# A change to a kernel

A Trainium2 kernel in raw Bass. Each change is traced through the code before it is run; then its result is given, and at the end why.

## The inputs

From the reference program:

~~~python
D_MODEL = 1024
BATCH = 1
SEQ = 512
DEPTH = 2
DEC_BATCH = 8
DEC_SEQ = 4
PAST_LEN = 4096
PAGE_SIZE = 128
MIX_WIDTH = D_MODEL
H_GLA = 4
DV_GLA = (MIX_WIDTH // 2) // H_GLA
DK_GLA = DV_GLA // 2
GATE_RANK = 16
GATE_TEMP = 16.0
H_RET = 4
DK_RET = (MIX_WIDTH // 2) // H_RET
DV_RET = DK_RET
D_FF = ((8 * D_MODEL // 3 + 127) // 128) * 128
CHUNK = 64
ROPE_BASE = 10000.0
EPS = 1e-6
PROJ_SIZES = (H_GLA * DK_GLA, H_GLA * DK_GLA, H_GLA * DV_GLA, H_GLA * DV_GLA, GATE_RANK,
              H_RET * DK_RET, H_RET * DK_RET, H_RET * DV_RET, H_RET * DV_RET)
PROJ_COLS = sum(PROJ_SIZES)
kernel_name = "hymba_gla_retnet_macaron_step"
_drawn_inputs = setup_inputs
def setup_inputs(seed: int = 0) -> dict:
    key = jax.random.key(seed)
    ks = jax.random.split(key, 16)
    f = jnp.float32
    nrm = lambda k, shape, s: jax.random.normal(k, shape, f) * s
    return {
        "x_prompt": nrm(ks[0], (BATCH, SEQ, D_MODEL), 1.0),
        "x_sample": nrm(ks[1], (DEC_BATCH, DEC_SEQ, D_MODEL), 1.0),
        "state_gla": nrm(ks[2], (DEPTH, DEC_BATCH, H_GLA, DK_GLA, DV_GLA), 2.0),
        "state_ret": nrm(ks[3], (DEPTH, DEC_BATCH, H_RET, DK_RET, DV_RET), 2.0),
        "norm_g": 1.0 + nrm(ks[4], (DEPTH, 6, D_MODEL), 0.05),
        "w1_gu": nrm(ks[5], (DEPTH, D_MODEL, 2 * D_FF), D_MODEL ** -0.5),
        "w1_down": nrm(ks[6], (DEPTH, D_FF, D_MODEL), D_FF ** -0.5),
        "w2_gu": nrm(ks[7], (DEPTH, D_MODEL, 2 * D_FF), D_MODEL ** -0.5),
        "w2_down": nrm(ks[8], (DEPTH, D_FF, D_MODEL), D_FF ** -0.5),
        "w_in": nrm(ks[9], (DEPTH, D_MODEL, PROJ_COLS), D_MODEL ** -0.5),
        "w_a2": nrm(ks[10], (DEPTH, GATE_RANK, H_GLA * DK_GLA), GATE_RANK ** -0.5),
        "b_a": nrm(ks[11], (DEPTH, H_GLA * DK_GLA), 0.1),
        "gn_gla": 1.0 + nrm(ks[12], (DEPTH, H_GLA * DV_GLA), 0.05),
        "gn_ret": 1.0 + nrm(ks[13], (DEPTH, H_RET * DV_RET), 0.05),
        "w_out": nrm(ks[14], (DEPTH, MIX_WIDTH, D_MODEL), MIX_WIDTH ** -0.5),
    }
def setup_inputs(seed=0):
    import zlib
    import numpy as np
    out = dict(_drawn_inputs(seed))
    spreads = {}
    factors = {}
    for name, (base, spread) in spreads.items():
        noise = np.random.default_rng([zlib.crc32(name.encode()), seed]).standard_normal(out[name].shape)
        drawn = base * np.exp(spread * noise) if base else spread * noise
        out[name] = __import__('jax').numpy.asarray(drawn.astype(out[name].dtype))
    for name, factor in factors.items():
        out[name] = (out[name] * factor).astype(out[name].dtype)
    return out
~~~

## The kernel

This version passes the check below. Parts that the changes do not touch are left out, as marked.

~~~python
from contextlib import ExitStack
import concourse.bass as bass
from concourse import mybir
F32 = mybir.dt.float32
F32R = mybir.dt.float32r
U8 = mybir.dt.uint8
ALU = mybir.AluOpType
ACT = mybir.ActivationFunctionType
AX = mybir.AxisListType
P = 128
EPS = 1e-6
LN_EXP = "natural_log_exp_and_others"
GATE_TEMP = 16.0
SPLIT_SLOTS = 4
UNITS = 4
UNIT_KT = 8
CH = 128
# ... lines 18 to 31 left out
def trunk_kernel(nc, x_prompt, x_sample, state_gla, state_ret, norm_g, w1_gu, w1_down, w2_gu, w2_down,
# ... lines 33 to 36 left out
    TP, D = x_prompt.shape[1:]
# ... lines 38 to 48 left out
    NCH = TP // CH
# ... lines 50 to 65 left out
    RET_K = RET_Q + HR * DKR
    RET_V = RET_K + HR * DKR
    RET_G = RET_V + HR * DV
    IN_GROUPS = (("qk_a", 0), ("q_r", RET_Q), ("k_r", RET_K), ("v_a", GLA_V), ("v_r", RET_V),
                 ("g_a", GLA_G), ("g_r", RET_G))
    NIN = 1 + UNITS * len(IN_GROUPS)
    UP_GROUPS, DOWN_GROUPS, OUT_GROUPS = KF // 2, KD, KD // UNITS
    UP = (0, UP_GROUPS + DOWN_GROUPS + len(IN_GROUPS) + OUT_GROUPS)
    DOWN = (UP[0] + UP_GROUPS, UP[1] + UP_GROUPS)
    WIN = DOWN[0] + DOWN_GROUPS
    WOUT = WIN + len(IN_GROUPS)
    GROUPS = DOWN[1] + DOWN_GROUPS
    NL = len(LEVELS)
    SCAN_SLOT = 5
    STEPS = ["q", "k"] + list(range(NL))
    STEP_SLOTS = [6, 8, 10, 12, 14, 15, 16, 17, 18, 19]
    DIFF_SLOT = dict(zip(STEP_SLOTS, STEPS))
    PROD_SLOT = dict(zip(STEP_SLOTS[1:], STEPS))
    SCORE_SLOT = {t + 1: s for t, s in PROD_SLOT.items() if s not in ("q", "k")}
    SCORE_SLOT.update({21: NL, 22: NL + 1})
    TAKE_SLOT = {t + 1: n for t, n in SCORE_SLOT.items()}
    DIAG_SLOT = STEP_SLOTS[-1] + 1
    ROT0 = 1 + UNITS
    V_LAST = 5 * UNITS
    G0 = V_LAST + 1
    S = NCH
    QUADS = P // TS
    KR, KG = HR * P, QT * P
    IN_ORDER = (1, 2, 3, 0) + tuple(range(4, NIN))
    IN_BANK = [6, 0, 2, 4] + [2 * (t % 2) for t in range(4, NIN)]
# ... lines 96 to 102 stand in the diff
    BACK_BANKS = ((2, 3), (5, 7), (1, 3), (5, 7), (1, 3))
    BACK_S_AT = 6
    DELTAS_BEHIND = {1: (0, 1), 2: (2, 3), 3: (4,), 4: (5, 6), 5: (7,)}
    UPDATE_ORDER = tuple(range(HG, HA)) + tuple(range(HG))
    with ExitStack() as ctx:
        def sb(name, shape, dt=F32):
            return ctx.enter_context(nc.sbuf_tensor(name, shape, dt))
        def sem(name):
            return ctx.enter_context(nc.semaphore(name))
        def sig(name, per_layer):
            return Signal(sem(name), per_layer)
        def overlay(*tensors):
            out = []
            with ExitStack() as place:
                for name, shape, dt in tensors:
                    out.append(place.enter_context(nc.sbuf_tensor(name, shape, dt)))
            return out
        x = sb("x", [P, KD, T])
        raw = sb("raw", [P, UNITS, UNIT_KT, P])
        w_hi = sb("w_hi", [P, SPLIT_SLOTS, UNIT_KT // 2, P], F32R)
        w_lo = sb("w_lo", [P, SPLIT_SLOTS, UNIT_KT // 2, P], F32R)
        cst = sb("cst", [P, consts.shape[1]])
        msk = sb("msk", [P, masks.shape[1]], U8)
        rstd_pre = sb("rstd_pre", [P, T])
        acc = sb("acc", [P, T])
        sq = sb("sq", [P, 2, T])
        tmp = sb("tmp", [P, 2, T])
        vecs = sb("vecs", [P, NV])
        chunk_decay = sb("chunk_decay", [P, QT, NCH + NS])
        s_gla = sb("s_gla", [P, 2, 2, QT, DV])
# ... lines 133 to 137 left out
        ret_state, gla_state, v_gla_s, v_split, k_split = overlay(
            ("ret_state", [P, HR, NS, DV], F32), ("gla_state", [P, QT, NS, DV], F32),
            ("v_gla_s", [TS, HG, P], F32), ("v_split", [P, HA, P], F32R),
            ("k_split", [P, HR * P + QT * P], F32R))
# ... lines 142 to 146 left out
        x_tok, vec_rows, mask_rows = overlay(("x_tok", [P, NCH + 1, D], F32), ("vec_rows", [P, P], F32),
                                             ("mask_rows", [P, masks.shape[1]], F32))
        y_tok, = overlay(("y_tok", [P, NCH + 1, D], F32))
        (qk_a, b_cum, e_buf, k_lvl, _, q_dec, k_dec, v_t, g_t, q_r, k_r, a_gla, a_gla_s, a_ret_s,
         w_a2_sb) = overlay(
# ... lines 152 to 158 left out
            ("a_gla", [P, 2, NCH, 2, CH], F32),
# ... lines 160 to 203 left out
        tables_loaded, masks_loaded, x_loaded = sem("tables_loaded"), sem("masks_loaded"), [sem(f"x_loaded{i}") for i in range(NCH)]
# ... lines 205 to 209 left out
        split_ready = [sem(f"split_ready{i}") for i in range(SPLIT_SLOTS)]
        split_used = [sem(f"split_used{i}") for i in range(SPLIT_SLOTS)]
# ... lines 212 to 237 left out
        NSTEP = NCH + 1
        turned, v_tok_ready, k_tok_ready = sig("turned", NSTEP + 1), sig("v_tok_ready", NCH), sig("k_tok_ready", NCH)
        qd_ready, q_zeroed, q_masked = sig("qd_ready", NCH - 1), sig("q_zeroed", 1), sig("q_masked", 1)
        ret_scores, a_ret_ready = sig("ret_scores", NSTEP), sig("a_ret_ready", NSTEP)
        state_delta, state_ready = sig("state_delta", NCH), sig("state_ready", NCH)
# ... lines 243 to 248 left out
        v_high, v_low = sig("v_high", 2), sig("v_low", 2)
        v_masked, s_delta, s_updated = sig("v_masked", HA), sig("s_delta", HA), sig("s_updated", HA)
# ... lines 251 to 260 left out
        def wait(eng, signal, l, i):
            eng.wait_ge(signal.sem, signal.at(l, i))
# ... lines 263 to 301 left out
        def _(sp):
            sp.dma_start(cst[:, 0:cc["cos"][0]], consts[:, 0:cc["cos"][0]]).then_inc(loaded, 16)
            for c_ in range(NCH // 2):
                sp.dma_start(x_tok[:, c_, :], x_prompt[0, c_ * P:(c_ + 1) * P, :]).then_inc(x_loaded[c_], 16)
            def unit(g, u, rows, kt):
                sp.wait_ge(split_ready[split_slot(u, 1)], 2 * g + (u // 2 + 1))
                sp.sem_inc(units_issued, 1)
# ... lines 309 to 318 left out
                with sp.Fori(0, DOWN_GROUPS) as m:
                    k_parts(l * GROUPS + DOWN[f] + m, w_down, l, bass.ds(m * P, P), DOWN_KT)
            with sp.Fori(0, DEPTH) as l:
                ffn(l, 0, w1_gu, w1_down)
                for j, (_, col) in enumerate(IN_GROUPS):
                    for u in range(UNITS):
                        unit(l * GROUPS + (WIN + j), u, w_in[l, :, col + u * P:col + (u + 1) * P], KD)
                for j in range(OUT_GROUPS):
                    for u in range(UNITS):
                        unit(l * GROUPS + (WOUT + j), u, w_out[l, :, j * (UNITS * P) + u * P:j * (UNITS * P) + (u + 1) * P], KD)
                    if j == 0:
                        sp.wait_ge(in_read.sem, l * NIN + NIN)
                        for h in range(HR):
                            sp.dma_start(ret_state[:, h, :, :], state_ret[l, :, h].rearrange("b k v -> k b v"))\
                                .then_inc(states_loaded, 16)
                        for q in range(QT):
                            sp.dma_start(gla_state[:, q, :, :], state_gla[l, :, 2 * q:2 * q + 2]
                                         .rearrange("b p k v -> (p k) b v")).then_inc(states_loaded, 16)
                ffn(l, 1, w2_gu, w2_down)
            y_rows = y_prompt[0].rearrange("(c p) d -> p c d", p=P)
            sp.wait_ge(y_copied, 4)
            sp.dma_start(y_rows[:, 0:2, :], y_tok[:, 0:2, :]).then_inc(stored, 16)
            sp.wait_ge(y_copied, 6)
            sp.dma_start(y_rows[:, 2:4, 0:W], y_tok[:, 2:4, 0:W]).then_inc(stored, 16)
            sp.wait_ge(y_copied_dve, 2)
            sp.dma_start(y_rows[:, 2:4, W:2 * W], y_tok[:, 2:4, W:2 * W]).then_inc(stored, 16)
            sp.wait_ge(y_copied, 7)
            sp.wait_ge(y_copied_dve, 3)
            sp.dma_start(y_sample.rearrange("b t d -> (b t) d"), y_tok[0:TS, NCH, :]).then_inc(stored, 16)
            sp.wait_ge(stored, 4 * 16)
# ... lines 349 to 356 stand in the diff
                    hi, lo = weight_place(u, half, k0, n, u in keep, own.get(u))
                    pool.wait_ge(hi_split, g * (2 * UNITS) + (i + 1))
                    pool.tensor_tensor(lo, raw[:, u, k0:k0 + n, :], hi.bitcast(F32), ALU.subtract)\
                        .then_inc(split_ready[split_slot(u, half)], 1)
            def spread_sample(l):
                wait(pool, in_read, l, NIN - 1)
                for n, src, dst in ((HA, v_t, v_spread), (HR, k_r, k_spread[:, 0:HR, :]), (QT, k_dec, k_spread[:, HR:HR + QT, :])):
                    o = pool.tensor_copy(dst.rearrange("p h (o t) -> p h o t", o=QUADS),
                                         src[:, :, TP:T].rearrange("p h (o t) -> p h o t", o=1).broadcast_to([P, n, QUADS, TS]))
                o.then_inc(rows_spread.sem, 1)
            def mask_queries(l):
                pool.wait_ge(tables_loaded, 16)
                wait(pool, o_ready, l, NCH - 2)
                pool.sem_inc(mask_begun, 1)
                pool.memset(acc[:, :], 0.0)
                pool.memset(v_tok[:, 0], 0.0).then_inc(q_zeroed.sem, 1)
                wait(pool, q_zeroed, l, 0)
                q_decay = c("q_decay").rearrange("p (h b t) -> p h b t", h=HR, b=1)[:, :, :, 0:DS]
                for n, src, dst in ((QT, q_dec, q_gla_s), (HR, q_r, q_ret_s)):
                    for b0, nb in ((0, NS - 1), (NS - 1, 1)):
                        t0, at, step_ = TP + b0 * DS, b0 * (TS + DS), (TS + DS if nb > 1 else DS)
                        scale = q_decay if n == HR else ones[:, 0:n * DS].rearrange("p (h b t) -> p h b t", h=n, b=1)
                        o = pool.tensor_tensor(
                            dst[:, :, at:at + nb * step_].rearrange("p h (b t) -> p h b t", b=nb)[:, :, :, 0:DS],
                            src[:, :, t0:t0 + nb * DS].rearrange("p h (b t) -> p h b t", b=nb),
                            scale.broadcast_to([P, n, nb, DS]), ALU.mult)
                o.then_inc(q_masked.sem, 1)
            for l in range(DEPTH):
                for f in range(2):
                    group(l * GROUPS + UP[f], FULL_KT, UNIT_ORDER if l or f else PAIR_ORDER, own=THIRD_OWN)
# ... lines 387 to 403 left out
        def _(pe):
            for s in range(SPLIT_SLOTS):
                pe.sem_inc(split_used[s], 1)
            def wait_split(g, u, half):
                pe.wait_ge(split_ready[split_slot(u, half)], 2 * g + (u // 2 + 3))
# ... lines 409 to 442 left out
            def turn_others():
                pe.wait_ge(sample_loaded, 16)
                pe.wait_ge(vec_ready, 1)
                for d in range(KD):
                    mm = pe.transpose(ps[:, 1, d * TS:(d + 1) * TS], x_tok[0:TS, NCH, d * P:(d + 1) * P], ident[0:TS, 0:TS])
                mm.then_inc(x_turned, 1)
                for c_ in range(NCH // 2, NCH):
                    pe.wait_ge(x_loaded[c_], 16)
# ... lines 451 to 479 left out
            def ffn(l, f):
# ... lines 481 to 483 left out
                elif l == 0:
                    keep_clock_up(WARM_UP, 2)
# ... lines 486 to 564 left out
            def level_scores(l, n):
# ... lines 566 to 571 left out
                for c_ in range(NCH):
# ... lines 573 to 579 left out
                if m < DS:
                    wait(pe, scores_taken, l, n - 1)
                    pe.sem_inc(sample_begun, 1)
# ... lines 583 to 588 left out
            def diagonal_scores(l, sample):
                wait(pe, diag_prod, l, 0)
                wait(pe, scores_taken, l, NL if sample else NL - 1)
                pe.sem_inc(sample_begun, 1)
# ... lines 593 to 598 left out
            def turn(l, c_):
# ... lines 600 to 604 left out
                elif c_ == 1:
                    wait(pe, o_normed, l, 0)
                elif c_ == 2:
# ... lines 608 to 619 left out
            def turn_sample(l, part):
                b0 = BANK0[S]
                if part == 0:
                    wait(pe, rows_spread, l, 0)
                    wait(pe, o_normed, l, NCH - 2)
                else:
                    wait(pe, o_gated, l, NCH - 3)
                for h in range(HG):
                    pe.transpose(ps[:, b0 + part, h * P:(h + 1) * P], v_spread[:, part * HG + h, :], ident)
                for i in range(QT if part else HR):
                    mm = pe.transpose(ps[:, b0 + 2 + part, i * P:(i + 1) * P], k_spread[:, part * HR + i, :], ident)
                mm.then_inc(turned.sem, 1)
            def scores(l, c_):
                t0, n, b0 = c_ * CH, (TS if c_ == S else CH), BANK0[c_]
                if c_ == S:
                    b0 = BANK0[NCH - 1] + 1
                    wait(pe, state_ready, l, NCH - 1)
# ... lines 637 to 643 left out
                if c_ == S:
# ... lines 645 to 676 left out
            def back(l, c_):
                n = TS if c_ == S else CH
# ... lines 679 to 682 left out
                elif c_ < S:
                    wait(pe, state_ready, l, c_)
                    if c_ == NCH - 1:
                        wait(pe, a_ret_ready, l, S)
# ... lines 687 to 693 left out
            def out_sample(l, heads):
                if heads[0] == 0:
                    wait(pe, q_masked, l, 0)
                    pe.wait_ge(states_loaded, l * STATE_LOADS + STATE_LOADS)
                    pe.sem_inc(sample_begun, 1)
                    wait(pe, v_low, l, 0)
                    wait(pe, k_decayed, l, 0)
                if heads[0] == HG:
                    wait(pe, v_low, l, 1)
                    wait(pe, a_ret_ready, l, S)
                def place(h):
                    a, i = out_slot(h)
                    return ps[0:TS, BANK0[S] + 2 * a, i * DV:(i + 1) * DV]
                for h in heads:
                    pe.matmul(place(h), a_gla_s[:, h % 2, h // 2, :] if h < HG else a_ret_s[:, h - HG, :],
                              v_gla_s[:, h, :] if h < HG else v_ret_s[:, h - HG, :], start=True, stop=False)
                for b in range(NS):
                    for h in heads:
                        if h < HG:
                            rows = slice(h % 2 * DKG, (h % 2 + 1) * DKG)
                            queries, state = q_gla_s[rows, h // 2, b * TS:(b + 1) * TS], gla_state[rows, h // 2, b, :]
                        else:
                            queries, state = q_ret_s[:, h - HG, b * TS:(b + 1) * TS], ret_state[:, h - HG, b, :]
                        mm = pe.matmul(place(h), queries, state, start=False, stop=(b == NS - 1))
                if heads[-1] == HA - 1:
                    mm.then_inc(o_ready.sem, 1)
            def sample_delta(l, i):
                h = UPDATE_ORDER[i]
                wait(pe, v_masked, l, i)
                if i == 0:
                    wait(pe, k_low, l, 0)
                if i >= 2:
                    wait(pe, s_updated, l, i - 2)
                else:
                    wait(pe, o_gated, l, S - 1)
                tile = HR + h // 2 if h < HG else h - HG
                keys = k_split[:, tile * P:(tile + 1) * P]
                for a in range(2):
                    mm = pe.matmul(ps[:, 2 * (i % 2) + a, :], keys,
                                   v_by_batch(i)[:, a * NS // 2:(a + 1) * NS // 2, :], start=True, stop=True)
                mm.then_inc(s_delta.sem, 1)
            def step(l, kind, c_):
                if kind == "turn":
                    turn(l, c_)
                elif kind == "scores":
                    scores(l, c_)
                else:
                    out(l, c_)
            def mixing_tail(l):
                back(l, 1)
                turn(l, 2)
                turn(l, 3)
                scores(l, 2)
                out(l, 2)
                scores(l, 3)
                out(l, 3, range(0, 2))
# ... lines 750 to 760 stand in the diff
                g = l * GROUPS + WOUT
                for half, k0, n in half_units(KD):
                    for j in range(2):
                        wait_split(g, j, half)
                    for k in range(n):
                        if k0 + k == BACK_S_AT:
                            back(l, S)
                        wait(pe, ol_ready, l, k0 + k)
                        for j in range(2):
                            s = split_slot(j, half)
                            products(w_hi[:, s, k, :], w_lo[:, s, k, :], o_hi, o_lo, k0 + k, 4 + 2 * j, k0 + k == 0,
                                     k0 + k == KD - 1, parts=(0,))
                for j in range(2):
                    for half, k0, n in half_units(KD):
                        s = split_slot(j, half)
                        for k in range(n):
                            wait(pe, ol_ready, l, 2 * HA + k0 + k)
                            mm = products(w_hi[:, s, k, :], w_lo[:, s, k, :], o_hi, o_lo, k0 + k, 4 + 2 * j, k0 + k == 0,
                                          k0 + k == KD - 1, parts=(1,))
                        mm.then_inc(split_used[s], 1)
            def out_projection(l):
                first_out_pair(l)
                for m in range(1, KD - 2):
                    if m > 1:
                        wait(pe, y_read, l, Y_AT[1] + m - 2)
                        unit(l * GROUPS + (WOUT + m // UNITS), m % UNITS, KD, o_hi, o_lo, 0, 4 + 2 * (m % 2), True, True)
                    for i in DELTAS_BEHIND[m]:
                        sample_delta(l, i)
                last_out_tiles(l)
            def last_out_tiles(l):
                g = l * GROUPS + (WOUT + OUT_GROUPS - 1)
                def slots_free(u):
                    for half in range(2):
                        pe.sem_inc(split_used[split_slot(u, half)], 1)
# ... lines 795 to 820 left out
            for c_ in range(NCH // 2):
                pe.wait_ge(x_loaded[c_], 16)
# ... lines 823 to 867 left out
        @block.scalar
        def _(act):
            def pre_high(l, q, a, k):
                wait_x(act, l, q, a, k)
                act.activation(xs_hi[:, k, TOK[a]], x[:, k, TOK[a]], ACT.Copy, scale=gain(l, 2 * q, k))\
                    .then_inc(xh_ready.sem, 1)
            def pre_square(l, q, j):
                act.activation(x_sq[:, 2 * j:2 * j + 2, :], x[:, 2 * j:2 * j + 2, :], ACT.Square).then_inc(xsq_ready.sem, 1)
            def root(dst, src, i, log_sig, ready_sig, l):
                act.activation(dst, src, ACT.Ln, bias=eps, scale=1.0 / D).then_inc(log_sig.sem, 1)
                wait(act, log_sig, l, i)
                act.activation(dst, dst, ACT.Exp, scale=-0.5).then_inc(ready_sig.sem, 1)
            def post_root(l, q, a):
                wait(act, post_sum, l, 2 * q + a)
                root(acc[:, TOK[a]], bank_part(4, a), 2 * q + a, post_log, post_ready, l)
            def split_high(g, u, kts, halves_of=(0, 1), keep=False, own=None):
                for half in halves_of:
                    if half == 0:
                        act.wait_ge(raw_ready[u], g * 16 + 16)
                    _, k0, n = half_units(kts[u])[half]
                    if not keep and own is None:
                        act.wait_ge(split_used[split_slot(u, half)], 2 * g + (u // 2 + 1))
                    hi, _ = weight_place(u, half, k0, n, keep, own)
                    act.activation(hi, raw[:, u, k0:k0 + n, :], ACT.Copy).then_inc(hi_split, 1)
            def split_in(l, t):
                if t < NIN:
                    split_high(l * GROUPS + (WIN + (t - 1) // UNITS), (t - 1) % UNITS, FULL_KT)
                else:
                    split_high(l * GROUPS + WOUT, t - NIN, FULL_KT)
            def first_group(l, q):
                return l * GROUPS + (UP[0], WIN, UP[1])[q]
# ... lines 899 to 908 stand in the diff
                if (l, q) in STATS_BEHIND:
                    post_root(*STATS_BEHIND[l, q], 1)
                if q != 2:
                    split_high(g, 2, FULL_KT, own=w_third)
                for k in range(KD):
                    pre_high(l, q, 1, k)
                    if k % 4 == 3:
                        pre_square(l, q, k // 2 - 1)
                        pre_square(l, q, k // 2)
                split_high(g, 3, FULL_KT)
                if q != 1:
                    split_high(g + 1, 0, FULL_KT)
                if q == 0:
                    act.dma_start(a_raw[:, :, :], w_in[l, :, A_LO:A_LO + GR].rearrange("(k p) m -> p k m", p=P))\
                        .then_inc(a_loaded, 16)
                elif q == 1:
                    for i in range(2):
                        act.dma_start(w_a2_sb[i * GR:(i + 1) * GR, :], w_a2[l]).then_inc(w_a2_loaded, 16)
                wait(act, pre_sum, l, q)
                for cols, place in STATS_PLACE:
                    o = act.activation(rstd_pre[:, cols], place, ACT.Ln, bias=eps, scale=1.0 / D)
                o.then_inc(pre_log.sem, 1)
                wait(act, pre_log, l, q)
                act.activation(rstd_pre[:, :], rstd_pre[:, :], ACT.Exp, scale=-0.5).then_inc(pre_ready.sem, 1)
            def up_pair(l, f, i, next_kts, units=((0, 1), (2, 3))):
                for par in range(2):
                    at = l * gate_scaled.per + i * 2 + (f * KF + par + 1)
                    act.wait_ge(gate_scaled.sem, at)
                    act.activation(tmp[:, 0, :], tmp[:, 0, :], ACT.Silu).then_inc(gate_silu.sem, 1)
                    act.wait_ge(h_prod.sem, at)
                    act.activation(h_hi[:, bass.ds(i * 2 + par, 1), :], tmp[:, 0:1, :], ACT.Copy).then_inc(hh_ready.sem, 1)
# ... lines 940 to 953 left out
            def split_before(l, q, g0, m):
# ... lines 955 to 957 left out
                elif m + 2 == KD - 1:
                    split_high(g0 + (m + 2) // UNITS, (m + 2) % UNITS, FULL_KT, (0,), own=w_fourth)
            def split_behind(l, q, g0, m):
# ... lines 961 to 964 left out
                elif m + 2 < KD - 1:
                    split_high(g0 + (m + 2) // UNITS, (m + 2) % UNITS, FULL_KT, own=w_third if m + 2 == KD - 2 else None)
                elif m + 2 < KD:
# ... lines 968 to 975 left out
            def post_norm(l, q, g0, last_unit, after_tile=None):
# ... lines 977 to 988 left out
                if q == 1:
# ... lines 990 to 1000 left out
                    for k in range(AHEAD_OF_6):
                        pre_high(l, 2, 0, k)
# ... lines 1003 to 1012 left out
                if not last:
                    for k in range(KD // 2):
                        pre_high(l + q // 2, (q + 1) % 3, 0, k)
# ... lines 1016 to 1029 left out
            def act_step(l, kind, c_):
                n, b0 = TS if c_ == S else CH, BANK0[c_]
                if kind == "turn":
                    wait(act, turned, l, c_)
                    if c_:
                        wait(act, state_delta, l, c_ - 1)
                    if c_ >= 2:
                        wait(act, o_ready, l, c_ - 2)
                    for i in range(2):
                        act.activation(v_tok[:, c_ % 2, 4 * i:4 * i + 4, :],
                                       ps[:, b0 + i, :].rearrange("p (h v) -> p h v", v=DV), ACT.Copy)
                    act.activation(k_tok[:, KR:KR + KG], ps[:, b0 + 3, 0:KG], ACT.Copy).then_inc(v_tok_ready.sem, 1)
                elif kind == "squares":
                    wait(act, o_ready, l, c_)
                    for a in range(2):
                        o = act.activation(sq[0:n, a, 0:4 * DV], ps[0:n, b0 + 2 * a, :], ACT.Square)
                    o.then_inc(o_sq.sem, 1)
                elif kind == "root":
                    if c_ < 2:
                        act.preload_act_table_set(LN_EXP)
                    wait(act, o_ms, l, c_)
                    act.activation(rms[0:n, 1, :], rms[0:n, 0, :], ACT.Ln, bias=eps[0:n], scale=1.0 / DV)\
                        .then_inc(o_log.sem, 1)
                    wait(act, o_log, l, c_)
                    act.activation(rms[0:n, 0, :], rms[0:n, 1, :], ACT.Exp, scale=-0.5).then_inc(o_root.sem, 1)
                    if c_ < 2:
                        act.preload_act_table(ACT.Silu)
# ... lines 1057 to 1062 left out
            def take_sample(l, part):
                wait(act, turned, l, S + part)
                bank = ps[:, BANK0[S] + part, :].rearrange("p (h v) -> p h v", v=DV)
                act.activation((v_gla_s, v_ret_s)[part][:, :, :], bank[0:TS], ACT.Copy)
                act.activation(v_split[:, HG * part:HG * part + HG, :], bank, ACT.Copy).then_inc(v_high.sem, 1)
            def take_sample_keys(l):
                act.activation(k_split[:, KR:KR + KG], ps[:, BANK0[S] + 3, 0:KG], ACT.Copy)
                wait(act, k_decayed, l, 0)
                act.activation(k_split[:, 0:KR], tmp[:, 0, 0:KR], ACT.Copy).then_inc(k_high.sem, 1)
            def store_prompt_states(l):
                last = NCH - 1
# ... lines 1074 to 1079 left out
            def high_outputs(l, part):
                if part == 0:
                    wait(act, first_gated, l, 0)
                wait(act, o_gated, l, (0, NCH - 2, S - 1)[part])
# ... lines 1084 to 1089 left out
            def store_sample_state(l, i):
# ... lines 1091 to 1095 left out
                elif h % 2:
# ... lines 1097 to 1105 left out
            act.dma_start(x_tok[0:TS, NCH, :], x_sample.rearrange("b t d -> (b t) d")).then_inc(sample_loaded, 16)
# ... lines 1107 to 1113 left out
            for c_ in range(NCH // 2, NCH):
                act.wait_ge(x_loaded[c_ - NCH // 2], 16)
                act.dma_start(x_tok[:, c_, :], x_prompt[0, c_ * P:(c_ + 1) * P, :]).then_inc(x_loaded[c_], 16)
            for l in range(DEPTH):
# ... lines 1118 to 1132 left out
                for t in range(SCAN_SLOT, NIN):
                    if t == NIN - 1:
                        act_step(l, "squares", 1)
                        act_step(l, "root", 1)
                        copy_first(l)
                    split_in(l, t + 2)
                    if ROT0 <= t < ROT0 + 2 * HR:
                        swap_halves(l, t)
                    if t in DIFF_SLOT:
                        s = DIFF_SLOT[t]
                        if s == "q":
                            wait(act, b_ready, l, 0)
                            act.activation(e_buf[:, :, :], b_cum[:, :, :], ACT.Exp, scale=1.0 / GATE_TEMP)\
                                .then_inc(exp_ready.sem, 1)
                        else:
                            n = 0 if s == "k" else 1 + s
                            wait(act, diff_ready, l, n)
                            act.activation(e_buf[:, :, :], e_buf[:, :, :], ACT.Exp, scale=1.0 / GATE_TEMP)\
                                .then_inc(exp_ready.sem, 1)
                    if t == G0 - 1:
                        act.preload_act_table(ACT.Silu)
                    if t >= G0:
                        wait(act, in_read, l, t)
                        act.activation(g_t[:, t - G0, :], g_t[:, t - G0, :], ACT.Silu).then_inc(silu_done.sem, 1)
                    if t in IN_SLOT_STEPS:
                        kind, c_ = IN_SLOT_STEPS[t]
                        for part in HALF_STEPS.get(kind, (kind,)):
                            act_step(l, part, c_)
                act_step(l, "turn", 2)
                act.preload_act_table_set(LN_EXP)
                act_step(l, "turn", 3)
                act_step(l, "squares", 2)
# ... lines 1165 to 1172 stand in the diff
                high_outputs(l, 1)
                act_step(l, "squares", S)
                act_step(l, "root", S)
                high_outputs(l, 2)
                post_norm(l, 1, l * GROUPS + WOUT, out_unit, after_tile=store_behind)
                pre_norm(l, 2, AHEAD_OF_6)
                up(l, 1)
                post_norm(l, 2, l * GROUPS + DOWN[1], down_unit)
            for n, (chunks, half) in enumerate(((range(0, 2), 0), (range(0, 2), 1), (range(2, 4), 0))):
                act.wait_ge(y_turned, n + 1)
                for c_ in chunks:
                    act.activation(y_tok[:, c_, half * W:(half + 1) * W], ps[:, 2 * c_ + half, :], ACT.Copy)\
                        .then_inc(y_copied, 1)
            act.wait_ge(y_turned, 5)
            act.activation(y_tok[0:TS, NCH, 0:W], ps[0:TS, 0, :], ACT.Copy).then_inc(y_copied, 1)
            act.wait_ge(states_stored, DEPTH * STATE_DMAS)
        @block.vector
        def _(dve):
            def pre_low(l, q, a, k):
                wait(dve, xh_ready, l, (2 * q + a) * KD + k)
                dve.scalar_tensor_tensor(out=xs_lo[:, k, TOK[a]], in0=x[:, k, TOK[a]], scalar=gain(l, 2 * q, k),
                                         in1=xs_hi[:, k, TOK[a]].bitcast(F32), op0=ALU.mult, op1=ALU.subtract)\
                   .then_inc(xs_ready.sem, 1)
            def add_x_squares(l, q):
                for n, (to, frm, size, ready, step) in enumerate(((0, 2, 2, 1, None), (4, 6, 2, 3, None), (0, 4, 2, None, 1),
                                                                  (0, 1, 1, None, 2))):
                    if ready is not None:
                        wait(dve, xsq_ready, l, q * KP + ready)
                    if step is not None:
                        wait(dve, xsq_step, l, q * KP + step)
# ... lines 1203 to 1301 left out
            def products(l, s):
# ... lines 1303 to 1305 left out
                if s == "q":
                    dve.tensor_copy(chunk_decay[:, :, 0:NCH], e_buf[:, :, CH - 1:TP:CH])
                    dve.tensor_copy(chunk_decay[:, :, NCH:NCH + NS], e_buf[:, :, TP + DS - 1:T:DS])
                    dve.tensor_tensor(q_dec[:, :, :], queries, e_buf[:, :, :], ALU.mult).then_inc(prod_ready.sem, 1)
                elif s == "k":
# ... lines 1311 to 1322 left out
            def take_scores(l, n):
# ... lines 1324 to 1327 left out
                for p in range(2):
                    if n < NL:
# ... lines 1330 to 1332 left out
                        o = dve.copy_predicated(
                            a_gla[:, p].rearrange("p c x (n h m) -> p (c x) n h m", h=2, m=m)[:, :, :, 1, :],
                            mask.rearrange("p (x n m) -> p x n m", x=1, m=m).broadcast_to([P, 2 * NCH, nb, m]),
                            ps[:, 4 + 2 * (n % 2) + p, :].rearrange("p (x n m) -> p x n m", x=2 * NCH, m=m))
# ... lines 1337 to 1344 left out
                    elif n == NL:
                        mask = msk[:, NL * (CH // 2):NL * (CH // 2) + CH].rearrange("p (x t) -> p x t", x=1)
                        for hh in range(QT):
                            o = dve.copy_predicated(a_gla[:, p, :, hh, :], mask.broadcast_to([P, NCH, CH]),
# ... lines 1349 to 1354 left out
            def turn_keys(l, c_):
                wait(dve, turned, l, c_)
                if 0 < c_ < S:
                    wait(dve, state_delta, l, c_ - 1)
                kt, decay = (tmp[:, 0, 0:KR], c("k_decay_s")) if c_ == S else (k_tok[:, 0:KR], c("k_decay"))
# ... lines 1360 to 1362 left out
                o.then_inc((k_decayed if c_ == S else k_tok_ready).sem, 1)
            def low_values(l, part):
                wait(dve, v_high, l, part)
                low, heads = slice(P // 2, P), slice(HG * part, HG * part + HG)
                dve.tensor_tensor(v_split[low, heads, :], ps[low, BANK0[S] + part, :].rearrange("p (h v) -> p h v", v=DV),
                                  v_split[low, heads, :].bitcast(F32), ALU.subtract).then_inc(v_low.sem, 1)
            def low_keys(l):
                wait(dve, k_high, l, 0)
                for at in (TS, 3 * TS):
                    low = slice(at, at + TS)
                    dve.tensor_tensor(k_split[low, 0:KR], tmp[low, 0, 0:KR], k_split[low, 0:KR].bitcast(F32), ALU.subtract)
                    o = dve.tensor_tensor(k_split[low, KR:KR + KG], ps[low, BANK0[S] + 3, 0:KG],
                                          k_split[low, KR:KR + KG].bitcast(F32), ALU.subtract)
                o.then_inc(k_low.sem, 1)
            def decay_scores(l, c_):
                t0 = c_ * CH
                wait(dve, ret_scores, l, c_)
                if c_ == S:
                    dve.tensor_tensor(a_ret_s.rearrange("p h t -> p (h t)"), ps[0:TS, BANK0[NCH - 1] + 1, 0:HR * TS],
# ... lines 1382 to 1387 left out
                if 0 < c_ < S:
# ... lines 1389 to 1416 left out
            def sum_squares(l, c_):
                n = TS if c_ == S else CH
# ... lines 1419 to 1423 left out
            def norm_outputs(l, c_):
                n = TS if c_ == S else CH
                wait(dve, o_root, l, c_)
                if c_:
                    wait(dve, o_turned, l, c_ - 1)
                for a in range(2):
                    o = dve.tensor_tensor(o_tok[0:n, 4 * a:4 * a + 4, :],
                                          ps[0:n, BANK0[c_] + 2 * a, :].rearrange("p (h v) -> p h v", v=DV),
                                          rms[0:n, 0, 4 * a:4 * a + 4].rearrange("p (h v) -> p h v", v=1)
                                          .broadcast_to([n, 4, DV]), ALU.mult)
                o.then_inc(o_normed.sem, 1)
            def gate_outputs(l, c_):
                t0, n = c_ * CH, TS if c_ == S else CH
                wait(dve, silu_done, l, HA - 1)
                if c_ == 0:
                    wait(dve, first_copied, l, 0)
                    for a in range(2):
                        v = v_t[:, 4 * a:4 * a + 4, 0:CH]
                        o = dve.tensor_tensor(v, v, g_t[:, 4 * a:4 * a + 4, 0:CH], ALU.mult)
                    o.then_inc(first_gated.sem, 1)
                    return
                wait(dve, o_turned, l, c_)
                for a in range(2):
                    o = dve.tensor_tensor(v_t[:, 4 * a:4 * a + 4, t0:t0 + n],
                                          ps[:, BACK_BANKS[c_][a], 0:4 * n].rearrange("p (h t) -> p h t", t=n),
                                          g_t[:, 4 * a:4 * a + 4, t0:t0 + n], ALU.mult)
                o.then_inc(o_gated.sem, 1)
            def low_outputs(l, part):
                for h in range(HA):
                    wait(dve, oh_ready, l, part * HA + h)
                    dve.scalar_tensor_tensor(out=o_lo[:, h, CONV[part]], in0=v_t[:, h, CONV[part]], scalar=head_gain(l, h),
                                             in1=o_hi[:, h, CONV[part]].bitcast(F32), op0=ALU.mult, op1=ALU.subtract)\
                       .then_inc(ol_ready.sem, 1)
            def mask_values(l, i):
                h = UPDATE_ORDER[i]
                if i >= 2:
                    wait(dve, s_delta, l, i - 2)
                dve.tensor_tensor(v_by_batch(i), v_split[:, h:h + 1, :].bitcast(F32).broadcast_to([P, NS, DV]),
                                  c("batch_mask").rearrange("p (b x) -> p b x", x=1).broadcast_to([P, NS, DV]),
                                  ALU.mult).then_inc(v_masked.sem, 1)
            def update_sample_state(l, i):
                h = UPDATE_ORDER[i]
                wait(dve, s_delta, l, i)
                delta = ps[:, 2 * (i % 2):2 * (i % 2) + 2, :]
                if h < HG:
                    rows, q = slice(h % 2 * DKG, (h % 2 + 1) * DKG), h // 2
                    for b in range(NS):
                        o = dve.scalar_tensor_tensor(out=gla_state[rows, q, b, :], in0=gla_state[rows, q, b, :],
                                                     scalar=chunk_decay[rows, q, NCH + b:NCH + b + 1],
                                                     in1=delta[rows, b // 4, b % 4 * DV:(b % 4 + 1) * DV],
                                                     op0=ALU.mult, op1=ALU.add)
                else:
                    s = ret_state[:, h - HG, :, :].rearrange("p (a b) v -> p a (b v)", a=2)
                    o = dve.scalar_tensor_tensor(out=s, in0=s, scalar=gammas[h - HG] ** DS, in1=delta, op0=ALU.mult,
                                                 op1=ALU.add)
                o.then_inc(s_updated.sem, 1)
            def dve_step(l, kind, c_):
                if kind == "turn":
                    turn_keys(l, c_)
                elif kind == "scores":
                    decay_scores(l, c_)
                elif kind == "state":
                    update_states(l, c_)
                elif kind == "squares":
                    sum_squares(l, c_)
                elif kind == "root":
                    norm_outputs(l, c_)
                else:
                    gate_outputs(l, c_)
            dve.wait_ge(loaded, LOADS)
# ... lines 1494 to 1521 left out
            for l in range(DEPTH):
# ... lines 1523 to 1526 left out
                for t in IN_ORDER:
# ... lines 1528 to 1532 left out
                    if t == NIN - 2:
                        dve_step(l, "scores", 1)
                        dve_step(l, "state", 1)
                    if t == NIN - 1:
                        dve_step(l, "squares", 1)
                        dve_step(l, "root", 1)
# ... lines 1539 to 1548 left out
                        wait(dve, z_ln, l, 0)
                        wait(dve, z_min, l, 0)
                        dve.tensor_tensor(k_lvl[:, :, :], k_lvl[:, :, :], e_buf[:, :, :], ALU.subtract)\
                           .then_inc(log_gate.sem, 1)
                        wait(dve, log_gate, l, 0)
                        for q in range(QT):
                            o = dve.tensor_tensor_scan(b_cum[:, q, :], c("scan_keep"), k_lvl[:, q, :], 0.0, ALU.mult, ALU.add)
                        o.then_inc(b_ready.sem, 1)
                    if ROT0 < t <= ROT0 + 2 * HR:
                        rotate(l, t - 1 - ROT0)
                    if t in PROD_SLOT:
                        products(l, PROD_SLOT[t])
                    if t in DIFF_SLOT:
                        exponents(l, DIFF_SLOT[t])
                    if t == DIAG_SLOT:
                        wait(dve, prod_ready, l, NL + 1)
                        dve.tensor_tensor(e_buf[:, :, :], qk_a[:, 0:QT, :], qk_a[:, QT:2 * QT, :], ALU.mult)\
                           .then_inc(diag_prod.sem, 1)
                    if t in IN_SLOT_STEPS:
                        kind, c_ = IN_SLOT_STEPS[t]
                        for part in HALF_STEPS.get(kind, (kind,)):
                            dve_step(l, part, c_)
                dve_step(l, "back", 1)
                dve_step(l, "turn", 2)
                dve_step(l, "scores", 2)
                dve_step(l, "state", 2)
                dve_step(l, "turn", 3)
                dve_step(l, "back", 0)
                dve_step(l, "scores", 3)
                dve_step(l, "squares", 2)
# ... lines 1579 to 1590 stand in the diff
                mask_values(l, 0)
                low_outputs(l, 1)
                dve_step(l, "squares", S)
                dve_step(l, "root", S)
                dve_step(l, "back", S)
                low_outputs(l, 2)
                mask_values(l, 1)
                for i in range(2):
                    update_sample_state(l, i)
                    mask_values(l, i + 2)
                for m in range(KD):
                    add_squares(l, 1, m)
                    for i in DELTAS_BEHIND.get(m, ()) if m > 1 else ():
                        update_sample_state(l, i)
                        if i + 2 < HA:
                            mask_values(l, i + 2)
                residual(l, 1, pre=(l, 2))
                up(l, 1)
                for m in range(KD):
                    add_squares(l, 2, m)
                residual(l, 2, pre=(l + 1, 0) if l + 1 < DEPTH else None)
            dve.wait_ge(y_turned, 4)
            for c_ in range(NCH // 2, NCH):
                dve.tensor_copy(y_tok[:, c_, W:2 * W], ps[:, 2 * c_ + 1, :]).then_inc(y_copied_dve, 1)
            dve.wait_ge(y_turned, 5)
            dve.tensor_copy(y_tok[0:TS, NCH, W:2 * W], ps[0:TS, 2, :]).then_inc(y_copied_dve, 1)
_INS = ["x_prompt", "x_sample", "state_gla", "state_ret", "norm_g", "w1_gu", "w1_down", "w2_gu", "w2_down",
        "w_in", "w_a2", "b_a", "gn_gla", "gn_ret", "w_out"]
PAST_LEN = 4096
ROPE_BASE = 10000.0
# ... lines 1621 to 1658 left out
    return tab, np.concatenate(parts, 1).astype(np.float32), [float(g) for g in gam]
def kernel(**inputs):
# ... lines 1661 to 1669 left out
    B, TP, D = given["x_prompt"].shape
# ... lines 1671 to 1682 left out
~~~

## The check

Each version is built for the chip and then run in the instruction-level simulator with its race detector on. The run must end, and the outputs must be finite and agree with the reference within bounds. A version can fail by a data race, a semaphore race, a deadlock, NaN or inf, wrong values, a read of memory that it has not written, or a refusal by the build. The simulator fills memory that was never written with NaN and refuses most reads of bytes that still belong to an earlier tile.

## Change 1, to the kernel above

~~~diff
--- before.py
+++ after.py
@@ -96,7 +96,7 @@
     IN_SLOT_STEPS = {23: ("turn", 0), 24: ("scores", 0), 25: ("out", 0), 26: ("turn", 1)}
     HALF_STEPS = {"out": ("squares", "root"), "scores": ("scores", "state")}
     TURN_BANKS = ((4, 5, 6, 7), (5, 6, 7, 3))
-    WARM_UP, AHEAD_OF_6 = 7, 4
+    WARM_UP, AHEAD_OF_6 = 4, 4
     STATS_AT, SUMS_AT = (2, 2, 4), 3
     assert NCH == 4
     BANK0 = (4, 4, 0, 4, 0)
@@ -349,8 +349,11 @@
         @block.gpsimd
         def _(pool):
             for s in range(SPLIT_SLOTS):
-                pool.sem_inc(split_ready[s], 2)
+                pool.sem_inc(split_ready[s], 1)
             pool.wait_ge(loaded, LOADS)
+            pool.wait_ge(x_loaded[NCH // 2 - 1], 16)
+            for s in range(SPLIT_SLOTS):
+                pool.sem_inc(split_ready[s], 1)
             def group(g, kts, order=UNIT_ORDER, keep=(), own={}):
                 for i, (u, half) in enumerate(order):
                     _, k0, n = half_units(kts[u])[half]
@@ -750,11 +753,11 @@
                 turn_sample(l, 0)
                 back(l, 2)
                 out(l, 3, range(2, HR))
-                turn_sample(l, 1)
                 scores(l, S)
                 out_sample(l, (0, 1))
+                turn_sample(l, 1)
+                out_sample(l, (2, 3))
                 back(l, 3)
-                out_sample(l, (2, 3))
                 for h in range(HG, HA):
                     out_sample(l, (h,))
             def first_out_pair(l):
@@ -899,10 +902,10 @@
             def pre_norm(l, q, first=0):
                 g = first_group(l, q)
                 for k in range(first, KD):
-                    pre_high(l, q, 0, k)
-                    if l == 0 and q == 0 and k % 4 == 3:
+                    if l == 0 and q == 0 and k % 4 == 0:
                         for u in range(2):
                             split_high(g, u, FULL_KT, (k // 4,))
+                    pre_high(l, q, 0, k)
                 if l == 0 and q == 0:
                     act.dma_start(cst[:, cc["cos"][0]:], consts[:, cc["cos"][0]:]).then_inc(tables_loaded, 16)
                     act.dma_start(mask_rows[:, :], masks).then_inc(masks_loaded, 16)
@@ -1165,8 +1168,8 @@
                 act_step(l, "root", 2)
                 take_sample(l, 0)
                 act_step(l, "squares", 3)
+                act_step(l, "root", 3)
                 take_sample(l, 1)
-                act_step(l, "root", 3)
                 take_sample_keys(l)
                 store_prompt_states(l)
                 high_outputs(l, 0)
@@ -1579,12 +1582,12 @@
                 dve_step(l, "root", 2)
                 dve_step(l, "state", 3)
                 low_values(l, 0)
+                dve_step(l, "turn", S)
                 dve_step(l, "back", 2)
-                dve_step(l, "turn", S)
                 dve_step(l, "squares", 3)
                 dve_step(l, "scores", S)
+                dve_step(l, "root", 3)
                 low_values(l, 1)
-                dve_step(l, "root", 3)
                 low_keys(l)
                 dve_step(l, "back", 3)
                 low_outputs(l, 0)
~~~

### Trace

1. The hunks in order:
 - `WARM_UP` goes from 7 to 4, used by `keep_clock_up(WARM_UP, 2)`.
 - Pool: the initial increment of `split_ready` becomes 1, then 1 more after `loaded` and `x_loaded[1]`.
 - PE tail: `turn_sample(l, 1)` moves behind `scores(l, S)` and `out_sample(0,1)`; `back(l, 3)` moves behind `out_sample(2,3)`. Banks 0 to 3, 5, 7.
 - ACT `pre_norm`: the first splits move from after k=3,7 to before k=0,4.
 - ACT tail: `root` 3 before `take_sample` 1.
 - DVE tail: `turn` S before `back` 2, and `root` 3 before `low_values` 1.

2. Warm-up. The only printed use is the count passed to a clock-keeping helper whose body is left out. Nothing printed ties a semaphore to 7.

3. Pool start. SP waits `2 * g + (u // 2 + 1)`: at g=0 that is 1 for units 0,1 and 2 for units 2,3. Units 0,1 go at once; units 2,3 wait for the second increment. Does this close a cycle? `x_loaded[1]` comes from an SP DMA issued before any unit, and DVE also waits `loaded >= LOADS` at its start. Some issuers of `loaded` are left out, so a gate of theirs on `units_issued` cannot be excluded. Counts: the first real split makes 3, and PE waits `2*g + u//2 + 3` = 3. At g=1, u=0 SP waits 3, u=2 waits 4: same totals as before. All increments come from Pool, so no foreign increment fills a wait.

4. ACT first splits. At k=0, `split_high(g, 0/1, FULL_KT, (0,))` waits `raw_ready >= 16`, from units 0,1, which need only `split_ready >= 1`. `split_used >= 1` comes from PE's opening increments. At k=4 half 1 follows. The order u0h0, u1h0, u0h1, u1h1 is unchanged, so Pool's `hi_split` counts match. k=0 is visited with first=0; the calling line is left out.

5. Tail values. Does `turn_sample(1)` still find its banks free? It writes banks 1 and 3. `back(2)` used (1,3), and `wait(pe, o_gated, l, NCH - 3)` is index 1, the gating of chunk 2. Closed.

6. Do `scores(S)` and `out_sample(0,1)` lose the `o_gated` order they had behind `turn_sample(1)`? `scores(S)` writes bank 5 and waits `state_ready` 3, which DVE issues after `back` 1 read banks 5,7. `out_sample(0,1)` writes banks 0/2. Bank 0 is read by `take_sample(0)` and `low_values(0)`: `v_low` 0 covers both, since DVE waited `v_high` 0. Bank 2 keys are read by `turn` S: `k_decayed` covers them. Chunk 2's norm reads of 0,2 are before `turn_sample(0)` by `o_normed` 2. Closed.

7. Zero regions. As the Trainium skill's PSUM page states, a start clears bits for the whole bank on the quadrants. `turn_sample(1)` touches banks 1,3 only, while sample groups lie in 0,2 and heads 0,1 finish before it. `out_slot` is left out; calls for (0,1) and (2,3) stay whole. No open group is crossed.

8. `back(3)` uses banks 5,7. Bank 5 holds S scores; it waits `a_ret_ready` S, after DVE's read. `out_sample(2,3)` needs `v_gla_s` and masks already waited for on the (0,1) call. Fine.

9. Deadlock walk. PE: turn0, back 2, out 3, scores S, out 0/1, turn1, out 2/3, back 3, heads 4+. DVE: low 0, turn S (needs turn0), back 2 (needs PE back 2), squares 3, scores S, root 3, low 1, low_keys, back 3. ACT: take 0, squares 3, root 3 (`o_ms` 3), take 1, keys. PE out 0/1 needs `k_decayed`, two DVE steps in. DVE root 3 needs ACT root 3, which needs only DVE squares 3. DVE low 1 needs ACT take 1, then PE turn1, which needs DVE back 2. All edges point backwards.

10. Buffers. Root 3 now may overlap `turn_sample(1)`: could `o_tok` hit `v_spread`? Norm 2 already writes all of `o_tok` before part 0's transposes, so an alias would already spoil them. `sq` is rewritten at S after `o_ms` 3. `tmp[:, 0, 0:KR]` is written by `turn` S slightly earlier; `back` 2 touches only `v_t`, `g_t`, PSUM. `o_tok` reuse keeps `o_turned` 2. `a_ret_s` may now be written before `turn_sample(1)` reads `v_spread`; the placement of `v_spread` is left out, so an overlap cannot be settled.

11. Forecast: no fault follows from the printed lines. The riskiest new access is `out_sample(0,1)` writing banks 0/2 ahead of part 1's turn, closed by the waits on `v_low` 0 and `k_decayed`. What remains is the left-out placement and start-up gating. A pass is expected.

Verdict before the run: it passes the check (chance of passing: 82 in 100).

### Result

The version failed with a data race.

~~~text
RaceCondition: Single-core race (core 0)
READ(v_split) without proper synchronization with prior op WRITE(v_split) which is DVE instruction #351, but this READ is only synchronized with DVE instructions through #350.
Prior Instruction I-14678 : DVE TensorTensor wait:S[v_high]>=2 out=[dt.float32r@v_split_set+66048:[[1024, 64], [1, 512]]] in=[dt.float32@ps_set+262656:[[4096, 64], [1, 512]], dt.float32@v_split_set+66048:[[1024, 64], [1, 512]]] op=AluOpType.subtract  update:S[v_low]++1
Current Instruction I-14704 : DVE TensorTensor out=[dt.float32r@v_rows_set+1024:[[2048, 128], [1, 1024]]] in=[dt.float32@v_split_set+512:[[1024, 128], [0, 8], [1, 128]], dt.float32@cst_set+3049:[[3057, 128], [1, 8], [0, 128]]] op=AluOpType.mult  update:S[v_masked]++1
~~~

## Trying a fix

The message says that DVE instruction #351, `low_values(l, 1)` (`v_high`>=2), writes `v_split` and that a later DVE multiply reads it while synchronized only through #350. The reader is `mask_values(l, 0)`: `UPDATE_ORDER[0]` is `HG`, at offset 4*128 = 512. Queue order is not completion, and nothing there waits on `v_low`. Before the change, `root` 3 followed `low_values(l, 1)`; its `o_normed` likely reached DVE again through PE's `back(l, 3)` and `o_turned`, covering the earlier write by accident. The hunk putting `root` 3 first leaves that chain ending one instruction short. `high_outputs(l, 0)` waits only for older gating. A repair must make DVE wait for its second `v_low` before the multiply. This keeps the new order. Later masks follow the same wait; part 0 precedes `root` 3.

~~~diff
--- before.py
+++ after.py
@@ -1592,4 +1592,5 @@
                 dve_step(l, "back", 3)
                 low_outputs(l, 0)
+                wait(dve, v_low, l, 1)
                 mask_values(l, 0)
                 low_outputs(l, 1)
~~~

The wait names the increment carried by the very write in the message, so the multiply is ordered behind it. The increment is earlier in DVE's own queue and its `v_high` comes from work already behind the moved steps, so no cycle arises; the next layer's `v_low` increments follow the wait. No count changes. The remaining risk is a second fault in later code, hidden so far, resting on overlays in left-out lines; it weighs little. Chance of passing: 88 in 100.

The patched version passed the check.

The run confirms that the race is gone and that none hidden behind it fails the check; the patched version was not run on a chip. The patch cures the fault: DVE waits for its own finished write. It keeps every hunk. The wait on the second `v_low` is not the only possible repair, although the text before the run says that a repair must have it: swapping `root` 3 back on DVE should restore the old cover, at the cost of that move, but this was not run. The account of the old protection guesses at `back`'s left-out lines.

## Why change 1 failed

The rule comes from the message: DVE program order does not synchronize a same-engine read after write. Of DVE's own work, a wait through another engine proves here only what that engine had waited for, directly or through others, and what is ahead of it on DVE; the old order likely lent this cover through `back(l, 3)`.

On a chip (not run) harm is not expected. The Trainium skill's VectorE page warns that such a read can be stale, but measured that one intervening DVE op removes it. Here `low_keys`, two gating ops and `low_outputs(l, 0)` intervene.

The trace in hindsight. Step 10 lists the buffers touched by the tail moves and covers `o_tok`, `sq`, `tmp` and `a_ret_s`, but never `v_split`, the output of the very `low_values(l, 1)` that `root` 3 jumped over. Step 9 checked only for cycles, so it could not show a lost completion proof. Both steps left unasked who proves `low_values(l, 1)` complete before DVE reads it.

The printed code pointed to it. In the failing version's printed lines `v_low` index 1 is waited for only by PE in `out_sample`. The printed DVE wait before the read that can prove the latest DVE work is `wait(dve, o_turned, l, c_)` for chunk 3, and it reaches back only to an instruction that PE waited for. The later `oh_ready` waits of `low_outputs(l, 0)` come from ACT, whose printed waits on DVE prove only earlier work. Step 11 therefore forecast a pass wrongly and named the wrong riskiest access: the bank 0/2 writes have their waits, while in the failing version no wait before the `v_split` read covered the write of `low_values(l, 1)`.

To carry over. When two instructions on one VectorE queue swap places, list every later reader of each one's output, those on the same queue included, and check that some wait before that reader still proves the write complete, because a chain through another engine proves only the instruction that engine waited for and those ahead of it.
